# A change to a kernel

A Trainium2 kernel in raw Bass. Each change is traced through the code before it is run; then its result is given, and at the end why.

## The inputs

From the reference program:

~~~python
D_MODEL = 1024
BATCH = 1
SEQ = 256
DEPTH = 2
HEAD_DIM = 64
ROPE_THETA = 10000.0
NORM_EPS = 1e-6
MOBA_HEADS = 8
MOBA_BLOCK = 256
MOBA_TOPK = 3
MOBA_Q_CHUNK = 128
MOBA_WIDTH = MOBA_HEADS * HEAD_DIM
RET_HEADS = 4
RET_QK_DIM = 64
RET_V_DIM = 128
RET_CHUNK = 128
RET_THETA = 10000.0
RET_QK_WIDTH = RET_HEADS * RET_QK_DIM
RET_V_WIDTH = RET_HEADS * RET_V_DIM
EVEN_IN_WIDTH = 3 * MOBA_WIDTH + 2 * RET_QK_WIDTH + 2 * RET_V_WIDTH
EVEN_MIX_WIDTH = MOBA_WIDTH + RET_V_WIDTH
DIL_HEADS = D_MODEL // HEAD_DIM
DIL_PATTERNS = ((128, 1), (512, 4), (2048, 16))
DIL_BLOCK = 128
ODD_IN_WIDTH = 3 * DIL_HEADS * HEAD_DIM
ODD_MIX_WIDTH = DIL_HEADS * HEAD_DIM
MOE_GROUPS = 4
MOE_EXPERTS_PER_GROUP = 8
MOE_EXPERTS = MOE_GROUPS * MOE_EXPERTS_PER_GROUP
MOE_TOPK = 2
MOE_HIDDEN = D_MODEL // 2
MOE_ROW_BLOCK = 128
kernel_name = 'hybrid_moba_retnet_dilated_hmoe'
_drawn_inputs = setup_inputs
def setup_inputs(seed: int = 0) -> dict:
    key = jax.random.key(seed)
    ks = jax.random.split(key, 17)
    n_even = (DEPTH + 1) // 2
    n_odd = DEPTH // 2
    def dense(k, shape, fan_in):
        return jax.random.normal(k, shape, jnp.float32) * (fan_in ** -0.5)
    def gain(k, shape):
        return 1.0 + 0.02 * jax.random.normal(k, shape, jnp.float32)
    return {
        'x': jax.random.normal(ks[0], (BATCH, SEQ, D_MODEL), jnp.float32),
        'mix_norm_even': gain(ks[1], (n_even, D_MODEL)),
        'w_in_even': dense(ks[2], (n_even, D_MODEL, EVEN_IN_WIDTH), D_MODEL),
        'w_out_even': dense(ks[3], (n_even, EVEN_MIX_WIDTH, D_MODEL), EVEN_MIX_WIDTH),
        'mix_norm_odd': gain(ks[4], (n_odd, D_MODEL)),
        'w_in_odd': dense(ks[5], (n_odd, D_MODEL, ODD_IN_WIDTH), D_MODEL),
        'w_out_odd': dense(ks[6], (n_odd, ODD_MIX_WIDTH, D_MODEL), ODD_MIX_WIDTH),
        'ffn_norm': gain(ks[7], (DEPTH, D_MODEL)),
        'w_router_group': dense(ks[8], (DEPTH, D_MODEL, MOE_GROUPS), D_MODEL),
        'b_router_group': 0.01 * jax.random.normal(ks[9], (DEPTH, MOE_GROUPS), jnp.float32),
        'w_router_expert': dense(ks[10], (DEPTH, D_MODEL, MOE_EXPERTS), D_MODEL),
        'b_router_expert': 0.01 * jax.random.normal(ks[11], (DEPTH, MOE_EXPERTS), jnp.float32),
        'w_expert_gate': dense(ks[12], (DEPTH, MOE_EXPERTS, D_MODEL, MOE_HIDDEN), D_MODEL),
        'w_expert_up': dense(ks[13], (DEPTH, MOE_EXPERTS, D_MODEL, MOE_HIDDEN), D_MODEL),
        'w_expert_down': dense(ks[14], (DEPTH, MOE_EXPERTS, MOE_HIDDEN, D_MODEL), MOE_HIDDEN),
        'final_norm': gain(ks[15], (D_MODEL,)),
    }
def setup_inputs(seed=0):
    import zlib
    import numpy as np
    out = dict(_drawn_inputs(seed))
    spreads = {}
    factors = {'mix_norm_odd': 2.889,
     'b_router_group': 3.303,
     'b_router_expert': 3.07,
     'final_norm': 2.862}
    for name, (base, spread) in spreads.items():
        noise = np.random.default_rng([zlib.crc32(name.encode()), seed]).standard_normal(out[name].shape)
        drawn = base * np.exp(spread * noise) if base else spread * noise
        out[name] = jnp.asarray(drawn.astype(out[name].dtype))
    for name, factor in factors.items():
        out[name] = (out[name] * factor).astype(out[name].dtype)
    return out
~~~

## The kernel

This version passes the check below. Parts that the changes do not touch are left out, as marked.

~~~python
from contextlib import ExitStack
import numpy as np
import concourse.bass as bass
from concourse import mybir
F32 = mybir.dt.float32
F32R = mybir.dt.float32r
I32 = mybir.dt.int32
U32 = mybir.dt.uint32
ALU = mybir.AluOpType
ACT = mybir.ActivationFunctionType
AX = mybir.AxisListType
P = 128
D = 1024
SEQ = 256
T = SEQ // P
C = D // P
LAYERS = 2
HEAD = 64
NW = 6
HEADS = (8, 16)
RET = 4
# ... lines 22 to 28 stand in the diff
TURN_AT = (4, 6)
COPY_AT = (6, 8)
PARTS = 4
LAG = 3
EXPERTS = 32
# ... lines 34 to 36 left out
GROUPS_OF = EXPERTS // GE
# ... lines 38 to 45 left out
W_OUT_AT = (9, 10)
SPLIT_AT = 10
MIX_AT = 11
QUARTER = D // 4
# ... lines 50 to 52 left out
UNIT = 4096
# ... lines 54 to 62 left out
CONST_AT = {}
# ... lines 64 to 68 left out
def shape_constants():
    f = np.float32
    out = np.zeros((P, CONST_COLS), f)
    def put(name, a):
        at, w = CONST_AT[name]
# ... lines 74 to 91 left out
    half = HEAD // 2
# ... lines 93 to 111 left out
class Chain:
    def __init__(self, eng, sem, base=0):
        self.eng, self.sem, self.base, self.n = eng, sem, base, 0
    def link(self, ins):
        self.n += 1
        ins.then_inc(self.sem, 1)
# ... lines 118 to 122 left out
GATE_STEPS = 4
SILU_LINKS = 3
def build(nc, x, mix_even, w_in_even, w_out_even, mix_odd, w_in_odd, w_out_odd, ffn_norm,
# ... lines 126 to 129 left out
    with ExitStack() as ctx:
        def sb(name, shape, dt=F32):
            return ctx.enter_context(nc.sbuf_tensor(name, shape, dt))
        def sem(name):
            return ctx.enter_context(nc.semaphore(name))
        def sems(name, n):
            return [sem(f"{name}{i}") for i in range(n)]
        def sb_at(name, shape, offset, dt):
            return nc.alloc_sbuf_tensor_at(name, shape, dt, offset=offset)
        def next_place():
            return -(-nc.sbuf_base // 32) * 32
# ... lines 141 to 147 stand in the diff
        gains_rt = sb("gains_rt", [P, LAYERS, C])
        w_rt = sb("w_rt", [P, LAYERS, C, GROUPS + EXPERTS])
        b_rt = sb("b_rt", [P, LAYERS, GROUPS + EXPERTS])
        small = sb("small", [P, 320])
        idx_u = sb("idx_u", [P, 2 * T, 8], U32)
        rounds_i = sb("rounds_i", [P, LAYERS], I32)
        psum = [ctx.enter_context(nc.psum_tensor(f"bank{i}", [P, 512], F32)) for i in range(8)]
        def const(name, *shape):
            at, w = CONST_AT[name]
            if name in ("ret_cos", "mask0"):
                v = ring[:, HEADS_AT, UNIT - HEAD_CONSTS + at - KEPT_CONSTS:UNIT - HEAD_CONSTS + at - KEPT_CONSTS + w]
            elif name == "mask1":
                v = ring[:, HEADS_AT, UNIT - w:UNIT]
            elif name == "decay":
                v = ring[:, MIX_AT, UNIT - w:UNIT]
            else:
                v = cst[:, at:at + w]
# ... lines 165 to 168 left out
        xn_t = xn[:, :].rearrange("p (t d) -> p t d", t=T)
        h_c = h[:, :, :].rearrange("p t (q c) -> p t c q", c=C)
        h_runs = h[:, :, :].rearrange("p t (c q) -> p t c q", c=C)
# ... lines 172 to 178 stand in the diff
        w_high = [split[:, b, 0, :] for b in range(PARTS)]
        w_low = [split[:, b, 1, :] for b in range(PARTS)]
        qT = ring[:, QT_AT, 0:2048].rearrange("p (a s) -> p a s", a=8)
        kT = ring[:, KT_AT, :].rearrange("p (h s) -> p h s", h=16)
        probT = [xn[:, 384 * i:384 * i + 384] for i in range(4)]
        v_sb = ring[:, HEADS_AT, 0:2048].rearrange("p (t d) -> p t d", t=T)
        prob = [ring[:, HEADS_AT, 2048 + 384 * i:2048 + 384 * i + 384] for i in range(4)]
# ... lines 186 to 192 stand in the diff
        hid = scratch[:, 1664:1792]
        h_flat = h[:, :, :].rearrange("p t d -> p (t d)")
# ... lines 195 to 199 left out
        masked = scratch[:, 1280:1344].rearrange("p (t e) -> p t e", t=T)
        chosen = scratch[:, 1344:1472].rearrange("p (t c e) -> p t c e", t=T, c=2)
        lf = scratch[:, 1472:1536].rearrange("p (t e) -> p t e", t=T)
        gain_row = ring[:, 0, 0:D]
# ... lines 204 to 221 left out
        cnt = small[:, 316:318]
# ... lines 223 to 232 left out
        w_arrived = sems("w_arrived", 8)
# ... lines 234 to 242 left out
        rstd_ready = sem("rstd_ready")
        xn_ready = sem("xn_ready")
# ... lines 245 to 251 stand in the diff
        w_high_ready = sem("w_high_ready")
        w_low_ready = sem("w_low_ready")
# ... lines 254 to 265 left out
        den_ready = sems("den_ready", LAYERS)
        p_ready = sems("p_ready", LAYERS)
# ... lines 268 to 274 stand in the diff
        ret_pow = sem("ret_pow")
# ... lines 276 to 283 stand in the diff
        gexp_done = sem("gexp_done")
        assigned = sem("assigned")
# ... lines 286 to 293 stand in the diff
        gated_ready = sems("gated_ready", LAYERS)
        gated_turned = sems("gated_turned", LAYERS)
# ... lines 296 to 312 left out
        def turn_bank(ph, t, q):
            return psum[4 + 2 * t + q if ph % 2 == 0 else 2 * (1 - t) + q]
        def mix_bank(n, t):
            return psum[t if n == 0 else 6 + t]
        block = ctx.enter_context(nc.Block())
        @block.sync
        def _(sp):
# ... lines 320 to 322 left out
            def load_pair(l, row, k):
                unit = PAIR_AT[k]
                sp.dma_start(ring[:, unit, :], gate_rows[row]).then_inc(pair_arrived[l][k], 16)
                sp.dma_start(ring[:, unit + 1, :], up_rows[row]).then_inc(pair_arrived[l][k], 16)
            def load_down(l, row, b):
                sp.dma_start(ring[:, DOWN_AT[b], :], down_rows[row]).then_inc(down_arrived[l][b], 16)
            def load_first(l):
                for k in range(GE - 1):
                    if k == 2:
                        sp.wait_ge(proj_done[l], T * NW)
                        load_w_out(l, 1)
                    else:
                        sp.wait_ge(proj_done[l], 2 * T * (k + 1))
                    load_pair(l, l * EXPERTS + k, k)
                sp.wait_ge(s_done[l], n_items[l])
                if l == 0:
                    sp.wait_ge(ret_normed, T)
# ... lines 340 to 350 stand in the diff
            def next_down(l, free, expert, b):
                sp.wait_ge(down_done[l], free + 1)
                load_down(l, l * EXPERTS + expert, b)
            def load_rest(l, r):
                def step(e, at, k):
                    next_down(l, e, at + GE, k)
                    next_pair(l, e + AHEAD, at + (GE + AHEAD), (k + AHEAD) % GE)
                with sp.Fori(0, GROUPS_OF - 2) as g:
                    for k in range(GE):
                        step(r * EXPERTS + GE * g + k, GE * g + k, k)
                for e in range(EXPERTS - 2 * GE, EXPERTS - GE - AHEAD):
                    step(r * EXPERTS + e, e, e % GE)
            def load_across(l, r):
                for k in range(GE + AHEAD):
                    e = r * EXPERTS + k - (GE + AHEAD)
                    next_down(l, e, EXPERTS - AHEAD + k if k < AHEAD else k - AHEAD, (k - AHEAD) % GE)
                    next_pair(l, e + AHEAD, k, k % GE)
            def load_w_out(l, n):
                sp.dma_start(ring[:, W_OUT_AT[n], :].rearrange("p (c n) -> p c n", c=C),
                             w_out[l][0].rearrange("(c p) n -> p c n", p=P)[:, :, 512 * n:512 * n + 512])\
                  .then_inc(w_arrived[6 + n], 16)
            for t in range(T):
                sp.dma_start(h[:, t, :], x[0, P * t:P * t + P, :]).then_inc(x_loaded[t], 16)
                if t == 0:
                    sp.dma_start(cst[:, 0:P], consts[:, 0:P]).then_inc(const_loaded[0], 16)
            def load_gain(i, g):
# ... lines 377 to 379 left out
                else:
                    sp.dma_start(gains[:, i, :], g.rearrange("(p c) -> p c", c=C)).then_inc(gain_loaded[i], 16)
            load_gain(0, mix[0][0])
            more = None
            for l in range(LAYERS):
                w_in_v = w_in[l][0].rearrange("(c p) n -> p c n" if l else "(p c) n -> p c n", c=C)
                for j in range(NW):
                    if l:
                        sp.wait_ge(gate_up_done[l - 1], expert_no(more, GROUPS_OF - 1, j // 2) + 1)
                    b = BLOCKS[l][j]
                    block, source = ring[:, j, :].rearrange("p (c n) -> p c n", c=C), w_in_v[:, :, 512 * b:512 * b + 512]
                    if j == 0:
                        for i, begun in enumerate(w_begun):
                            part = slice(2 * i, 2 * i + 2)
                            sp.dma_start(block[:, part, :], source[:, part, :]).then_inc(begun, 16)
                        sp.dma_start(block[:, C // 2:, :], source[:, C // 2:, :]).then_inc(w_arrived[j], 16)
                        if l == 0:
                            sp.dma_start(cst[:, P:], consts[:, P:KEPT_CONSTS]).then_inc(const_loaded[1], 16)
                            for i, g in ((1, ffn_norm[0]), (3, ffn_norm[1])):
                                load_gain(i, g)
                    else:
                        sp.dma_start(block, source).then_inc(w_arrived[j], 16)
# ... lines 402 to 406 left out
                if l == 0:
                    for m in range(LAYERS):
                        for dst, src in ((w_rt[:, m, :, 0:GROUPS], w_group[m].rearrange("(c p) e -> p c e", c=C)),
# ... lines 410 to 412 left out
                            sp.dma_start(dst, src).then_inc(router_loaded, 16)
                        sp.dma_start(gains_rt[:, m, :], ffn_norm[m].rearrange("(c p) -> p c", c=C),
                                     allow_slow_non_contiguous=True).then_inc(router_loaded, 16)
                    load_gain(2, mix[1][0])
                if l:
                    first = CONST_AT["mask1"][0]
                    sp.wait_ge(down_done[l - 1], expert_no(more, GROUPS_OF - 1, 0) + 1)
                    sp.dma_start(const("mask1"), consts[:, first:first + 3 * P]).then_inc(const_loaded[3], 16)
                    sp.wait_ge(down_done[l - 1], expert_no(more, GROUPS_OF - 1, 1) + 1)
                load_w_out(l, 0)
# ... lines 423 to 429 stand in the diff
                        load_rest(l, r)
                        load_across(l, r + 1)
                load_rest(l, more)
                for e in range(EXPERTS - GE - AHEAD, EXPERTS - GE):
                    next_down(l, more * EXPERTS + e, e + GE, e % GE)
            for t in range(T):
                sp.wait_ge(out_ready[t], 1)
                sp.dma_start(out[0, P * t:P * t + P, :], xn_t[:, t, :]).then_inc(out_stored, 16)
            sp.wait_ge(out_stored, T * 16)
        @block.gpsimd
        def _(pool):
# ... lines 441 to 446 left out
            def gates(l):
                steps = 0
# ... lines 449 to 456 stand in the diff
                step(pool.tensor_tensor(weight[:, :, 0], by, const("ones")[:, 0:T], ALU.mult))
                step(pool.tensor_tensor(weight[:, :, 1], by, e, ALU.mult))
                step(pool.tensor_tensor(gterm[:], chosen, weight.unsqueeze(3).broadcast_to([P, T, 2, EXPERTS]),
                                        ALU.mult))
                step(pool.tensor_tensor(gate[:, :, 0:EXPERTS], gterm[:, :, 0, :], gterm[:, :, 1, :], ALU.add))
                assert steps == GATE_STEPS
            for l in range(LAYERS):
# ... lines 464 to 471 left out
                for m in range(HEADS[l]):
# ... lines 473 to 484 left out
        @block.scalar
# ... lines 486 to 492 stand in the diff
                               ACT.Square, accum_out=sq[:, t, half:half + 1]).then_inc(squared, 1)
            def copy_qkT(l, s):
                act.wait_ge(rot_turned[l], s + 1)
                j, t = divmod(s, T)
                src = psum[4 + s % 2][:, :].rearrange("p (a s) -> p a s", a=4)
                cols = slice(P * t, P * t + P)
# ... lines 499 to 502 left out
                if q_pairs:
                    a, n = q_pairs
                    last = act.copy(qT[:, a:a + n, cols], src[:, 0:n, :])
                if k_pairs:
# ... lines 507 to 510 left out
                    act.copy(kv[0:HEAD, a:a + n, 0, cols], src[0:HEAD, 4 - n:4, :])
                    last = act.copy(kv[HEAD:P, a:a + n, 1, cols], src[HEAD:P, 4 - n:4, :])
                last.then_inc(qkT_ready[l], 1)
            def exponentials(l, m):
                act.wait_ge(s_out[l], m + 1)
                b = prob[(n_ret[l] + m) % 4]
                for t, cols in ((0, slice(0, P)), (1, slice(P, 3 * P))):
                    last = act.activation(b[:, cols], b[:, cols], ACT.Exp, bias=negm[:, m, t:t + 1], scale=-1.0,
                                          accum_out=den[:, m, t:t + 1])
                last.then_inc(exp_done[l], 1)
            def copy_pT(l, m):
                act.wait_ge(p_turned[l], m + 1)
                if m >= 4:
                    act.wait_ge(pair_done[l], (m - 4) // 2 + 1)
# ... lines 525 to 531 stand in the diff
                    act.wait_ge(hid_ready[l], e)
                act.activation(eg, psum[6][:, 0:P], ACT.Exp, scale=-1.0)
                act.copy(gu, psum[6][:, 0:2 * P]).then_inc(gate_up_out[l], 1)
            def finish_expert(l, e):
                act.wait_ge(gated_turned[l], e + 1)
                act.copy(gatedT, psum[7][:, 0:SEQ]).then_inc(gatedT_ready[l], 1)
                act.wait_ge(down_done[l], e + 1)
                act.copy(y_sb, psum[4][:, 0:QUARTER]).then_inc(y_ready[l], 1)
# ... lines 540 to 548 left out
            def split_hT(l, q):
                for t in range(T):
                    act.wait_ge(h_turned, 4 * (2 * l) + 2 * q + t + 1)
                    act.copy(h_high[:, 4 * q:4 * q + 4, P * t:P * t + P],
                             turn_bank(2 * l, t, q)[:, :].rearrange("p (a s) -> p a s", a=4)).then_inc(h_high_ready, 1)
            def split_chunks(l, j, first_c, last_c):
                for c in range(first_c, last_c):
# ... lines 556 to 558 left out
                    elif c in (0, C // 2):
                        act.wait_ge(w_arrived[j], 16 * (l + 1))
# ... lines 561 to 568 left out
            def block_out(l, j):
                for t in range(T):
# ... lines 571 to 577 left out
                    else:
                        at = 512 * (j - (NW - 2))
                        act.activation(v_sb[:, t, at:at + 512], psum[s % 4][:, :], ACT.Copy,
                                       scale=rstd[:, t:t + 1]).then_inc(bank_out[l][s % 4], 1)
            for l in range(LAYERS):
# ... lines 583 to 610 left out
                for i in range(HEADS[l] + LAG + 4):
                    if i < HEADS[l]:
                        exponentials(l, i)
                    if 0 <= i - LAG < HEADS[l]:
                        copy_pT(l, i - LAG)
                    if 0 <= i - LAG - 3 < HEADS[l] and (i - LAG) % 2 == 0:
                        copy_oT(l, (i - LAG - 3) // 2)
# ... lines 618 to 636 stand in the diff
                for t in range(T):
                    if t:
                        act.wait_ge(rstd_ready, T * (2 * l + 1) + t + 1)
                        act.wait_ge(logits_done, T * l + t + 1)
                        act.activation(xn_c[:, t, :, :], h_c[:, t, :, :], ACT.Copy,
                                       scale=rstd[:, t:t + 1]).then_inc(xn_scaled, 1)
                    act.wait_ge(gmax_ready, T * l + t + 1)
# ... lines 644 to 653 stand in the diff
                        with act.Fori(0, GROUPS_OF - 1) as g:
                            group(l, r, g)
# ... lines 656 to 662 left out
                act.wait_ge(scattered[l], (more + 1) * EXPERTS)
                if l < LAYERS - 1:
                    for q in (0, 2):
                        act.copy(h[:, :, QUARTER * q:QUARTER * q + QUARTER], acc[q]).then_inc(h_even_back, 1)
                else:
# ... lines 668 to 675 left out
                    act.activation(xn_t[:, 0, :], xn_t[:, 0, :], ACT.Copy, scale=rstd[:, 0:1]).then_inc(out_ready[0], 1)
        @block.tensor
        def _(pe):
# ... lines 679 to 687 left out
            def project(l, j, first_c, last_c):
                for c in range(first_c, last_c):
                    u = C * j + c
                    pe.wait_ge(w_low_ready, l * NW * C + u + 1)
                    for t in range(T):
# ... lines 693 to 697 left out
                        high, low = h_high[:, c, P * t:P * t + P], h_low[:, c, P * t:P * t + P]
# ... lines 699 to 746 left out
            def values(l, a):
                pe.wait_ge(pT_ready[l], 2 * a + 2)
                if a >= 2:
                    pe.wait_ge(oT_ready[l], a - 1)
                bank = psum[4 + a % 2]
                for kt in range(T):
                    for m in (2 * a, 2 * a + 1):
                        lo = HEAD * (m % 2)
                        cols = slice(P * kt, SEQ)
                        pT = probT[m % 4][:, 0:SEQ] if kt == 0 else probT[m % 4][:, SEQ:SEQ + P]
                        last = pe.matmul(bank[lo:lo + HEAD, cols], v_sb[:, kt, HEAD * m:HEAD * m + HEAD], pT,
                                         start=(kt == 0), stop=(kt == T - 1), tile_position=(0, lo))
                last.then_inc(pair_done[l], 1)
# ... lines 760 to 814 left out
            def group(l, r, g, after):
                for k in range(GE):
# ... lines 817 to 825 left out
                    elif after:
# ... lines 827 to 848 stand in the diff
                    for c in range(4):
# ... lines 850 to 862 stand in the diff
                if q:
                    last.then_inc(logits_done, 1)
            pe.wait_ge(warm_ready, 1)
            keep_warm(2, ring[:, HEADS_AT, 0:512])
# ... lines 867 to 871 left out
            for l in range(LAYERS):
# ... lines 873 to 884 left out
                for i in range(n_items[l] + LAG + 3):
# ... lines 886 to 893 left out
                    if 0 <= m - LAG < HEADS[l]:
                        turn_p(l, m - LAG)
                    if 0 <= m - LAG - 2 < HEADS[l] and (m - LAG) % 2:
# ... lines 897 to 910 stand in the diff
                turn_mixed(l, 1, 0)
                mix_product(l, 1, 0, order[5:])
                pe.wait_ge(w_rt_ready, 1)
                mix_product(l, 1, 1, order[:2])
                turn_mixed(l, 0, 1)
                logits(l, 0, 0)
                mix_product(l, 1, 1, order[2:4])
                logits(l, 0, 1)
                logits(l, 1, 0)
                mix_product(l, 1, 1, order[4:])
# ... lines 921 to 937 left out
                for q in range(4):
# ... lines 939 to 945 stand in the diff
                        with pe.Fori(0, GROUPS_OF - 1) as g:
# ... lines 947 to 960 left out
        def _(dve):
            norm_link = Chain(dve, dve_norm).link
            def variance(ph, t, squares):
                one = slice(t, t + 1)
                dve.wait_ge(squared, 4 * ph + squares)
                norm_link(dve.tensor_tensor(sumsq[:, one], sq[:, t, 0:1], sq[:, t, 1:2], ALU.add))
                dve.tensor_scalar(var[:, one], sumsq[:, one], 1.0 / D, EPS, ALU.mult, ALU.add).then_inc(var_ready, 1)
            def inverse_root(ph, t):
                one, link = slice(t, t + 1), norm_link
# ... lines 970 to 972 left out
                link(dve.tensor_scalar(newt[:, one], newt[:, one], -0.5, 1.5, ALU.mult, ALU.add))
                if ph == 0:
                    link(dve.scalar_tensor_tensor(out=neg_rstd[:, one], in0=rstd[:, one], scalar=-1.0,
# ... lines 976 to 982 stand in the diff
                for t in range(T):
                    dve.wait_ge(h_high_ready, 4 * l + 2 * q + t + 1)
                    part = (slice(None), slice(4 * q, 4 * q + 4), slice(P * t, P * t + P))
                    dve.tensor_tensor(h_low[part], turn_bank(2 * l, t, q)[:, :].rearrange("p (a s) -> p a s", a=4),
                                      h_high[part], ALU.subtract).then_inc(hT_ready, 1)
            def split_chunks(l, j, first_c, last_c):
                for c in range(first_c, last_c):
                    u = C * j + c
                    dve.wait_ge(w_high_ready, l * NW * C + u + 1)
                    dve.scalar_tensor_tensor(out=w_low[u % PARTS], in0=ring[:, j, 512 * c:512 * c + 512],
                                             scalar=gains[:, 2 * l, c:c + 1], in1=w_high[u % PARTS],
                                             op0=ALU.mult, op1=ALU.subtract).then_inc(w_low_ready, 1)
            def swish(t, half, link):
# ... lines 996 to 1000 left out
            def turned_out(l, t, q):
                dve.wait_ge(h_turned, 4 * (2 * l + 1) + 2 * q + t + 1)
                dve.tensor_copy(hT[t][:, 4 * q:4 * q + 4, :],
                                turn_bank(2 * l + 1, t, q)[:, :].rearrange("p (a s) -> p a s", a=4)).then_inc(hT_last, 1)
            def rotate(l, s, link):
# ... lines 1006 to 1032 left out
                dve.tensor_tensor(rot[s % 3], rot[s % 3], rot_tmp, ALU.add).then_inc(rot_ready[l], 1)
# ... lines 1034 to 1056 left out
            def retention_step(m, link):
                if m in (2, 3):
# ... lines 1059 to 1067 left out
                    if t:
                        dve.tensor_scalar(rvar.rearrange("p (t h) -> p t h", t=T), rstat[:, :, :, 1], EPS, None,
                                          ALU.add).then_inc(ret_var, 1)
# ... lines 1071 to 1077 left out
                elif m in (6, 7):
                    t = m - 6
                    for n in range(RET):
                        at = RET * t + n
# ... lines 1082 to 1085 left out
            def route(l, t, link):
                dve.wait_ge(logits_done, T * l + t + 1)
# ... lines 1088 to 1109 left out
                link(dve.tensor_tensor(chosen[:, t, :, :],
                                       const("iota")[:, 0:EXPERTS].unsqueeze(1).broadcast_to([P, 2, EXPERTS]),
                                       pair.unsqueeze(2).broadcast_to([P, 2, EXPERTS]), ALU.is_equal))
                dve.tensor_tensor(asg[:, t, :], chosen[:, t, 0, :], chosen[:, t, 1, :], ALU.add)\
                   .then_inc(assigned, 1)
            def places(l, link):
                dve.wait_ge(gexp_done, T * (l + 1))
                by = gv[:, 8:10]
                link(dve.scalar_tensor_tensor(out=by, in0=gv[:, 4:6], scalar=1.0, in1=gv[:, 2:4],
                                              op0=ALU.add, op1=ALU.mult))
                dve.reciprocal(by, by).then_inc(first_gates, 1)
                dve.wait_ge(counts_done, l + 1)
# ... lines 1122 to 1128 stand in the diff
                                              in1=asg[:], op0=ALU.add, op1=ALU.mult))
            def choose_slots(l, no, first_expert):
# ... lines 1131 to 1179 left out
            dve.memset(ring[:, HEADS_AT, 0:512], 0.0).then_inc(warm_ready, 1)
            norm_link(dve.memset(lg, -FAR))
            for l in range(LAYERS):
# ... lines 1183 to 1209 left out
                if l == 0:
                    dve.wait_ge(router_loaded, 5 * LAYERS * 16)
                    for m in range(LAYERS):
                        last = dve.tensor_tensor(w_rt[:, m, :, :], w_rt[:, m, :, :],
                                                 gains_rt[:, m, :].unsqueeze(2).broadcast_to([P, C, GROUPS + EXPERTS]),
                                                 ALU.mult)
                    last.then_inc(w_rt_ready, 1)
# ... lines 1217 to 1236 stand in the diff
                        turned_out(l, t, 1)
# ... lines 1238 to 1244 stand in the diff
                columns(l, 0)
# ... lines 1246 to 1257 stand in the diff
                        def next_round():
                            dve.tensor_scalar(posm[:, :, 0:EXPERTS], posm[:, :, 0:EXPERTS], -float(SLOTS), None,
                                              ALU.add).then_inc(round_begun[l], 1)
# ... lines 1261 to 1270 left out
                dve.wait_ge(scattered[l], (more + 1) * EXPERTS)
# ... lines 1272 to 1277 left out
            for q in (2, 3, 0, 1):
                if q < 2:
                    dve.wait_ge(squared, squares + T * (q + 1))
                cols = slice(QUARTER * q, QUARTER * q + QUARTER)
# ... lines 1282 to 1285 left out
            dve.tensor_scalar(var, sumsq, 1.0 / D, EPS, ALU.mult, ALU.add).then_inc(var_ready, T)
# ... lines 1287 to 1293 left out
            dve.tensor_scalar(xn_t[:, 1, :], xn_t[:, 1, :], rstd[:, 1:2], None, ALU.mult).then_inc(out_ready[1], 1)
# ... lines 1295 to 1312 left out
~~~

## The check

Each version is built for the chip and then run in the instruction-level simulator with its race detector on. The run must end, and the outputs must be finite and agree with the reference within bounds. A version can fail by a data race, a semaphore race, a deadlock, NaN or inf, wrong values, a read of memory that it has not written, or a refusal by the build. The simulator fills memory that was never written with NaN and refuses most reads of bytes that still belong to an earlier tile.

## Change 1, to the kernel above

~~~diff
--- before.py
+++ after.py
@@ -22,7 +22,11 @@
 ROTATED = (3, 4)
 BLOCKS = ((0, 1, 3, 5, 2, 4), (0, 1, 2, 3, 4, 5))
 MIX_ORDER = ((0, 1, 4, 5, 6, 7, 2, 3), tuple(range(D // P)))
-MIX_EARLY = ({1: (0,), 2: (1,), 3: (4, 5)}, {1: (0,), 2: (1,), 3: (2, 3)})
+MIX_EARLY = {1: (0,), 2: (1,), 3: (2, 3)}
+MIX_PARTS = 3
+MIX_TURNS = ((0, 0), (0, 1), (0, 2), (0, 3), (0, 4), (1, 0), (0, 5), (1, 1), (0, 6), (1, 2), (0, 7), (1, 3),
+             (1, 4), (1, 5), (1, 6), (1, 7))
+MIX_TURN = {at: i for i, at in enumerate(MIX_TURNS)}
 LOGITS_AT = 5
 RG = 3
 ROTATE_AT = (4, 6)
@@ -141,7 +145,9 @@
         ring_at = next_place()
         ring = sb("ring", [P, UNITS, UNIT])
         h = sb("h", [P, T, D])
+        xn_at = next_place()
         xn = sb("xn", [P, T * D])
+        scratch_at = next_place()
         scratch = sb("scratch", [P, 1792])
         cst = sb("cst", [P, KEPT_CONSTS])
         gains = sb("gains", [P, 2 * LAYERS, C])
@@ -172,7 +178,16 @@
         xn_c = xn[:, :].rearrange("p (t c q) -> p t c q", t=T, c=C)
         rot = [xn[:, 512 * i:512 * i + 512] for i in range(3)]
         rot_tmp = xn[:, 1536:2048]
-        oT = ring[:, MIX_AT, 0:2048].rearrange("p (c s) -> p c s", c=C)
+        o_high = sb_at("o_high", [P, C, SEQ], ring_at + 4 * MIX_AT * UNIT, F32R)
+        o_low = sb_at("o_low", [P, C, SEQ], ring_at + 4 * (MIX_AT * UNIT + 2048), F32R)
+        mix_low = [sb_at(f"mix_low{n}", [P, C, 512], ring_at + 4 * W_OUT_AT[n] * UNIT, F32R) for n in range(2)]
+        mix_parts = sb_at("mix_parts", [P, MIX_PARTS, 512], scratch_at, F32R)
+        mix_first = sb_at("mix_first", [P, C // 2, 512], xn_at, F32R)
+        mix_last = sb_at("mix_last", [P, C // 2, 512], ring_at + 4 * W_OUT_AT[0] * UNIT, F32R)
+        def mix_high(n, i):
+            if n == 0:
+                return mix_parts[:, i % MIX_PARTS, :]
+            return mix_first[:, i, :] if i < C // 2 else mix_last[:, i - C // 2, :]
         h_low = sb_at("h_low", [P, C, SEQ], ring_at + 4 * MIX_AT * UNIT, F32R)
         h_high = sb_at("h_high", [P, C, SEQ], ring_at + 4 * (QT_AT * UNIT + 2048), F32R)
         split = sb_at("split", [P, PARTS, 2, 512], ring_at + 4 * SPLIT_AT * UNIT, F32R)
@@ -186,7 +201,7 @@
         rg = ring[:, KT_AT, 3072:4096].rearrange("p (t d) -> p t d", t=T)
         o_ret = ring[:, MIX_AT, 2048:3072].rearrange("p (t d) -> p t d", t=T)
         xT = scratch[:, 0:1024].rearrange("p (c s) -> p c s", c=C)
-        hT = [xT, xn[:, D:2 * D].rearrange("p (c s) -> p c s", c=C)]
+        hT = [xT, ring[:, W_OUT_AT[0], 2048:2048 + D].rearrange("p (c s) -> p c s", c=C)]
         onehot = scratch[:, 1024:1280].rearrange("p (t k s) -> p t k s", t=T, k=GE)
         eg = scratch[:, 1280:1408]
         gu = scratch[:, 1408:1664]
@@ -245,7 +260,7 @@
         xn_scaled = sem("xn_scaled")
         h_turned = sem("h_turned")
         hT_ready = sem("hT_ready")
-        hT_copied = sems("hT_copied", LAYERS)
+        hT_copied = sem("hT_copied")
         hT_last = sem("hT_last")
         w_rt_ready = sem("w_rt_ready")
         h_high_ready = sem("h_high_ready")
@@ -268,7 +283,13 @@
         p_turned = sems("p_turned", LAYERS)
         pT_ready = sems("pT_ready", LAYERS)
         pair_done = sems("pair_done", LAYERS)
+        oT_high = sem("oT_high")
         oT_ready = sems("oT_ready", LAYERS)
+        retT_high = sem("retT_high")
+        mix_high_ready = sem("mix_high_ready")
+        mix_low_ready = sem("mix_low_ready")
+        mix_part_used = sem("mix_part_used")
+        mix_xn_used = sem("mix_xn_used")
         ret_ready = sem("ret_ready")
         ret_done = sem("ret_done")
         ret_var = sem("ret_var")
@@ -276,8 +297,8 @@
         ret_normed = sem("ret_normed")
         ret_turned = sem("ret_turned")
         retT_ready = sem("retT_ready")
-        mixed = sems("mixed", LAYERS)
-        mix_added = sems("mix_added", LAYERS)
+        mixed = sem("mixed")
+        mix_added = sem("mix_added")
         dve_attn = sems("dve_attn", LAYERS)
         logits_done = sem("logits_done")
         gmax_ready = sem("gmax_ready")
@@ -286,8 +307,8 @@
         counts_done = sem("counts_done")
         pos_done = sem("pos_done")
         first_gates = sem("first_gates")
-        gate_steps = sems("gate_steps", LAYERS)
-        rounds_ready = sems("rounds_ready", LAYERS)
+        gate_steps = sem("gate_steps")
+        rounds_ready = sem("rounds_ready")
         round_begun = sems("round_begun", LAYERS)
         dve_route = sems("dve_route", LAYERS)
         onehot_ready = sems("onehot_ready", LAYERS)
@@ -340,11 +361,11 @@
                 load_pair(l, l * EXPERTS + GE - 1, GE - 1)
                 sp.wait_ge(pair_done[l], HEADS[l] // 2)
                 load_down(l, l * EXPERTS, 0)
-                sp.wait_ge(mixed[l], T)
-                load_down(l, l * EXPERTS + 1, 1)
-                sp.wait_ge(mixed[l], T * 2)
+                sp.wait_ge(mixed, 2 * T * l + T * 2)
                 for k in range(2, GE):
                     load_down(l, l * EXPERTS + k, k)
+                sp.wait_ge(logits_done, T * (l + 1))
+                load_down(l, l * EXPERTS + 1, 1)
             def next_pair(l, free, expert, k):
                 sp.wait_ge(gate_up_done[l], free + 1)
                 load_pair(l, l * EXPERTS + expert, k)
@@ -423,7 +444,7 @@
                 load_first(l)
                 for e in range(AHEAD):
                     next_pair(l, e, e + GE, e)
-                sp.wait_ge(rounds_ready[l], 1)
+                sp.wait_ge(rounds_ready, l + 1)
                 more = sp.value_load(rounds_i[0:1, l:l + 1], min_val=0, max_val=MAX_ROUNDS - 1)
                 with sp.If(more > 0):
                     with sp.Fori(0, more) as r:
@@ -449,8 +470,8 @@
                 def step(ins):
                     nonlocal steps
                     steps += 1
-                    ins.then_inc(gate_steps[l], 1)
-                    pool.wait_ge(gate_steps[l], steps)
+                    ins.then_inc(gate_steps, 1)
+                    pool.wait_ge(gate_steps, GATE_STEPS * l + steps)
                 e, by = gv[:, 4:6], gv[:, 8:10]
                 weight = gv[:, 10:14].rearrange("p (t c) -> p t c", t=T)
                 pool.wait_ge(first_gates, l + 1)
@@ -486,7 +507,7 @@
         def _(act):
             def square(ph, t, half):
                 if ph % 2:
-                    unused = mix_bank(1, t)[:, :] if half else xn_t[:, 0, 512 * t:512 * t + 512]
+                    unused = mix_bank(1, t)[:, :] if half else scratch[:, 1024:1536]
                 else:
                     unused = xn_t[:, t, 512 * half:512 * half + 512]
                 act.activation(unused, h[:, t, 512 * half:512 * half + 512],
@@ -525,7 +546,18 @@
                 act.copy(probT[m % 4], psum[2 + m % 2][:, 0:3 * P]).then_inc(pT_ready[l], 1)
             def copy_oT(l, a):
                 act.wait_ge(pair_done[l], a + 1)
-                act.copy(oT[:, a, :], psum[4 + a % 2][:, 0:SEQ]).then_inc(oT_ready[l], 1)
+                act.copy(o_high[:, a, :], psum[4 + a % 2][:, 0:SEQ]).then_inc(oT_high, 1)
+            def split_mix(l, n, i):
+                c = MIX_ORDER[l][i]
+                if i == 0:
+                    act.wait_ge(w_arrived[6 + n], 16 * (l + 1))
+                if n == 0 and i >= MIX_PARTS:
+                    act.wait_ge(mix_part_used, l * (C - MIX_PARTS) + i - MIX_PARTS + 1)
+                if n and i == 0:
+                    act.wait_ge(pair_done[l], HEADS[l] // 2)
+                if n and i == C // 2:
+                    act.wait_ge(mixed, 2 * T * l + T)
+                act.copy(mix_high(n, i), ring[:, W_OUT_AT[n], 512 * c:512 * c + 512]).then_inc(mix_high_ready, 1)
             def silu_inputs(l, e, first=False):
                 act.wait_ge(gate_up_done[l], e + 1)
                 if not first:
@@ -618,19 +650,23 @@
                     if l == 0 and i == HEADS[l] + 2:
                         for t in range(T):
                             act.wait_ge(ret_turned, t + 1)
-                            act.copy(oT[:, 4:8, P * t:P * t + P],
-                                     psum[6 + t][:, :].rearrange("p (a s) -> p a s", a=4)).then_inc(retT_ready, 1)
+                            act.copy(o_high[:, 4:8, P * t:P * t + P],
+                                     psum[6 + t][:, :].rearrange("p (a s) -> p a s", a=4)).then_inc(retT_high, 1)
+                    if 0 <= i - HEADS[l] < MIX_PARTS:
+                        split_mix(l, *MIX_TURNS[i - HEADS[l]])
+                for at in MIX_TURNS[MIX_PARTS:]:
+                    split_mix(l, *at)
                 def turned_out(t, q):
                     act.wait_ge(h_turned, 4 * (2 * l + 1) + 2 * q + t + 1)
                     act.copy(hT[t][:, 4 * q:4 * q + 4, :],
-                             turn_bank(2 * l + 1, t, q)[:, :].rearrange("p (a s) -> p a s", a=4)).then_inc(hT_copied[l], 1)
+                             turn_bank(2 * l + 1, t, q)[:, :].rearrange("p (a s) -> p a s", a=4)).then_inc(hT_copied, 1)
                 for t in range(T):
-                    act.wait_ge(mix_added[l], t + 1)
+                    act.wait_ge(mix_added, 2 * T * l + t + 1)
                     square(2 * l + 1, t, 0)
                 for t in range(T):
                     turned_out(t, 0)
                 for t in range(T):
-                    act.wait_ge(mix_added[l], T + t + 1)
+                    act.wait_ge(mix_added, 2 * T * l + T + t + 1)
                     square(2 * l + 1, t, 1)
                     if t == 0:
                         turned_out(0, 1)
@@ -644,10 +680,10 @@
                     act.activation(expg[:, t, :], lg[:, t, 0:GROUPS], ACT.Exp, bias=gv[:, t:t + 1],
                                    accum_out=gv[:, 2 + t:3 + t])
                     act.activation(gv[:, 4 + t:5 + t], gv[:, 6 + t:7 + t], ACT.Exp).then_inc(gexp_done, 1)
-                act.wait_ge(gate_steps[l], GATE_STEPS)
+                act.wait_ge(gate_steps, GATE_STEPS * (l + 1))
                 for k in range(AHEAD):
                     silu_inputs(l, k, first=(k == 0))
-                act.wait_ge(rounds_ready[l], 1)
+                act.wait_ge(rounds_ready, l + 1)
                 more = act.value_load(rounds_i[0:1, l:l + 1], min_val=0, max_val=MAX_ROUNDS - 1)
                 with act.If(more > 0):
                     with act.Fori(0, more) as r:
@@ -827,22 +863,32 @@
                         gate_up(l, *after, k - (GE - AHEAD))
                     if k == GE - AHEAD - 1 and after:
                         gather(l, group_no(*after))
-            def mix_product(l, n, t, features=range(C)):
-                for c in features:
-                    last = pe.matmul(mix_bank(n, t)[:, :], oT[:, c, P * t:P * t + P],
-                                     ring[:, W_OUT_AT[n], 512 * c:512 * c + 512],
-                                     start=(c == MIX_ORDER[l][0]), stop=(c == MIX_ORDER[l][-1]))
-                if c == MIX_ORDER[l][-1]:
-                    last.then_inc(mixed[l], 1)
-            def mix_early(l, features):
-                pe.wait_ge(w_arrived[6], 16 * (l + 1))
-                for c in features:
+            def mix_product(l, n, t, places):
+                for i in places:
+                    c = MIX_ORDER[l][i]
+                    if n == 0 or t == 0:
+                        pe.wait_ge(mix_low_ready, len(MIX_TURNS) * l + MIX_TURN[n, i] + 1)
+                    cols = slice(P * t, P * t + P)
+                    high, low = o_high[:, c, cols], o_low[:, (c + C // 2) % C, cols]
+                    out = mix_bank(n, t)[:, :]
+                    pe.matmul(out, high, mix_high(n, i), start=(i == 0), stop=False)
+                    pe.matmul(out, low, mix_high(n, i), start=False, stop=False)
+                    last = pe.matmul(out, high, mix_low[n][:, c, :], start=False, stop=(i == C - 1))
+                    if (n, t) == (0, 1) and i < C - MIX_PARTS:
+                        last.then_inc(mix_part_used, 1)
+                    if (n, t, i) == (1, 1, 1):
+                        last.then_inc(mix_xn_used, 1)
+                    if i == C - 1:
+                        last.then_inc(mixed, 1)
+            def mix_both(l, places):
+                for i in places:
+                    c = MIX_ORDER[l][i]
                     if c < HEADS[l] // 2:
                         pe.wait_ge(oT_ready[l], c + 1)
                     else:
                         pe.wait_ge(retT_ready, T)
                     for t in range(T):
-                        mix_product(l, 0, t, (c,))
+                        mix_product(l, 0, t, (i,))
             def turn_retained():
                 for t in range(T):
                     pe.wait_ge(ret_normed, t + 1)
@@ -850,13 +896,13 @@
                         last = pe.transpose(psum[6 + t][:, P * c:P * c + P], o_ret[:, t, P * c:P * c + P], ident)
                     last.then_inc(ret_turned, 1)
             def turn_mixed(l, t, q):
-                pe.wait_ge(mix_added[l], T * q + t + 1)
+                pe.wait_ge(mix_added, 2 * T * l + T * q + t + 1)
                 turn_part(2 * l + 1, t, q)
             def logits(l, t, q):
                 if (t, q) == (1, 1):
                     pe.wait_ge(hT_last, l + 1)
                 else:
-                    pe.wait_ge(hT_copied[l], 2 * q + t + 1)
+                    pe.wait_ge(hT_copied, (2 * T - 1) * l + 2 * q + t + 1)
                 for c in range(4 * q, 4 * q + 4):
                     last = pe.matmul(psum[4 + t][:, 0:36], hT[t][:, c, :],
                                      w_rt[:, l, c, :], start=(c == 0), stop=(c == C - 1))
@@ -897,14 +943,12 @@
                         values(l, (m - LAG - 2) // 2)
                     if l == 0 and m == HEADS[l] + 2:
                         turn_retained()
-                    if m - HEADS[l] in MIX_EARLY[l]:
+                    if m - HEADS[l] in MIX_EARLY:
                         if m == HEADS[l] + 1:
                             pe.wait_ge(s_out[l], HEADS[l])
-                        mix_early(l, MIX_EARLY[l][m - HEADS[l]])
-                early = sum(MIX_EARLY[l].values(), ())
-                mix_early(l, MIX_ORDER[l][len(early):])
-                order = MIX_ORDER[l]
-                pe.wait_ge(w_arrived[7], 16 * (l + 1))
+                        mix_both(l, MIX_EARLY[m - HEADS[l]])
+                order = range(C)
+                mix_both(l, order[sum(map(len, MIX_EARLY.values())):])
                 mix_product(l, 1, 0, order[:3])
                 turn_mixed(l, 0, 0)
                 mix_product(l, 1, 0, order[3:5])
@@ -939,7 +983,7 @@
                     start_sums(q)
                 for k in range(2, AHEAD):
                     gate_up(l, 0, 0, k)
-                pe.wait_ge(rounds_ready[l], 1)
+                pe.wait_ge(rounds_ready, l + 1)
                 more = pe.value_load(rounds_i[0:1, l:l + 1], min_val=0, max_val=MAX_ROUNDS - 1)
                 with pe.If(more > 0):
                     with pe.Fori(0, more) as r:
@@ -976,7 +1020,8 @@
                                                   in1=newt[:, one], op0=ALU.mult, op1=ALU.mult))
                 dve.tensor_tensor(rstd[:, one], rstd[:, one], newt[:, one], ALU.mult).then_inc(rstd_ready, 1)
                 dve.wait_ge(rstd_ready, T * ph + t + 1)
-            def scale_rows(t):
+            def scale_rows(l, t):
+                dve.wait_ge(mix_xn_used, l + 1)
                 dve.tensor_scalar(xn_c[:, t, :, :], h[:, t, :].rearrange("p (q c) -> p c q", c=C),
                                   rstd[:, t:t + 1], None, ALU.mult).then_inc(xn_ready, 1)
             def split_columns(l, q):
@@ -1122,7 +1167,7 @@
                 link(dve.reduce_max(cnt[:, 0:1], psum[4][:, 0:32], AX.X))
                 link(dve.tensor_scalar(limhit[:], const("limits"), cnt[:, 0:1], None, ALU.is_lt))
                 link(dve.reduce_sum(cnt[:, 1:2], limhit[:], AX.X))
-                dve.tensor_copy(rounds_i[:, l:l + 1], cnt[:, 1:2]).then_inc(rounds_ready[l], 1)
+                dve.tensor_copy(rounds_i[:, l:l + 1], cnt[:, 1:2]).then_inc(rounds_ready, 1)
                 dve.wait_ge(pos_done, l + 1)
                 link(dve.scalar_tensor_tensor(out=posm[:, :, 0:EXPERTS],
                                               in0=psum[6][:, 0:64].rearrange("p (t e) -> p t e", t=T), scalar=1.0,
@@ -1217,20 +1262,46 @@
                 dve.wait_ge(const_loaded[2 + l], (3 if l == 0 else 1) * 16)
                 for n in range(n_ret[l]):
                     decayed(n)
-                for m in range(HEADS[l] + 1):
+                def low_mix(n, i):
+                    c = MIX_ORDER[l][i]
+                    dve.wait_ge(mix_high_ready, len(MIX_TURNS) * l + MIX_TURN[n, i] + 1)
+                    dve.tensor_tensor(mix_low[n][:, c, :], ring[:, W_OUT_AT[n], 512 * c:512 * c + 512], mix_high(n, i),
+                                      ALU.subtract).then_inc(mix_low_ready, 1)
+                def low_oT(a):
+                    dve.wait_ge(oT_high, l * HEADS[0] // 2 + a + 1)
+                    dve.tensor_tensor(o_low[:, (a + C // 2) % C, :], psum[4 + a % 2][:, 0:SEQ], o_high[:, a, :],
+                                      ALU.subtract).then_inc(oT_ready[l], 1)
+                for m in range(HEADS[l] + LAG + 4):
                     if m < HEADS[l]:
                         head_max(l, m)
-                    if m:
+                    if 0 < m <= HEADS[l]:
                         head_sum(l, m - 1, link)
-                    if l == 0:
+                    if l == 0 and m <= HEADS[l]:
                         retention_step(m, link)
+                    a, odd = divmod(m - LAG - 4, 2)
+                    if a >= 0 and not odd:
+                        low_oT(a)
+                    if l == 0 and m == HEADS[l] + 3:
+                        for t in range(T):
+                            dve.wait_ge(retT_high, t + 1)
+                            dve.tensor_tensor(o_low[:, 0:4, P * t:P * t + P],
+                                              psum[6 + t][:, :].rearrange("p (a s) -> p a s", a=4),
+                                              o_high[:, 4:8, P * t:P * t + P], ALU.subtract).then_inc(retT_ready, 1)
+                    if 0 <= m - HEADS[l] - 1 < MIX_PARTS:
+                        low_mix(*MIX_TURNS[m - HEADS[l] - 1])
+                for at in MIX_TURNS[MIX_PARTS:-4]:
+                    low_mix(*at)
                 route_link = Chain(dve, dve_route[l]).link
                 def add_mixed(n, t):
-                    dve.wait_ge(mixed[l], 2 * n + t + 1)
+                    dve.wait_ge(mixed, 2 * T * l + 2 * n + t + 1)
                     hv = h[:, t, 512 * n:512 * n + 512]
-                    dve.tensor_tensor(hv, hv, mix_bank(n, t)[:, :], ALU.add).then_inc(mix_added[l], 1)
+                    dve.tensor_tensor(hv, hv, mix_bank(n, t)[:, :], ALU.add).then_inc(mix_added, 1)
+                late = MIX_TURNS[-4:]
                 for t in range(T):
                     add_mixed(0, t)
+                    low_mix(*late[t])
+                for at in late[T:]:
+                    low_mix(*at)
                 for t in range(T):
                     add_mixed(1, t)
                     if t:
@@ -1238,7 +1309,7 @@
                     variance(2 * l + 1, t, 3 + t)
                     inverse_root(2 * l + 1, t)
                     if t == 0:
-                        scale_rows(t)
+                        scale_rows(l, t)
                     route(l, t, route_link)
                 places(l, route_link)
                 choose_slots(l, 0, 0)
@@ -1246,12 +1317,12 @@
                 dve.wait_ge(sums_begun, l + 1)
                 for k in range(2):
                     hidden(l, k, k, first=(k == 0))
-                dve.wait_ge(gate_steps[l], GATE_STEPS)
+                dve.wait_ge(gate_steps, GATE_STEPS * (l + 1))
                 for k in range(AHEAD):
                     gate_slots(l, k, k)
                 for k in range(2, AHEAD):
                     hidden(l, k, k)
-                dve.wait_ge(rounds_ready[l], 1)
+                dve.wait_ge(rounds_ready, l + 1)
                 more = dve.value_load(rounds_i[0:1, l:l + 1], min_val=0, max_val=MAX_ROUNDS - 1)
                 with dve.If(more > 0):
                     with dve.Fori(0, more) as r:
~~~

### Trace

1. Hunks in order.
- Constants: `MIX_EARLY` becomes one dict of places; `MIX_PARTS = 3`, `MIX_TURNS` (16 pairs) and `MIX_TURN` are new.
- Allocation: `xn_at` and `scratch_at` are recorded.
- Views: `oT` goes; `o_high`, `o_low`, `mix_low`, `mix_parts`, `mix_first`, `mix_last` are F32R aliases of ring, scratch and xn. `hT[1]` moves to `W_OUT_AT[0]`.
- Semaphores: six per-layer pairs merge into `hT_copied`, `mixed`, `mix_added`, `gate_steps`, `rounds_ready` and others; `oT_high`, `retT_high`, `mix_high_ready`, `mix_low_ready`, `mix_part_used`, `mix_xn_used` are new.
- SP: the load of down slot 1 moves behind `logits_done`.
- Pool: `gate_steps` counts across layers.
- ACT: `square` dumps into scratch; `copy_oT` writes `o_high`; `split_mix` runs three times in the head loop and 13 times after it.
- PE: `mix_product` issues three matmuls per place, gated by `mix_low_ready`; `mix_both` replaces `mix_early`.
- DVE: `scale_rows` waits `mix_xn_used`; the head loop grows to `HEADS[l] + LAG + 4` with `low_oT`, the retention low part and `low_mix`; the add phase holds the last four `low_mix`.

2. Sizes of the aliases. `o_high` and `o_low` take 8 x 256 = 2048 words each, filling unit `MIX_AT` exactly. `mix_parts` takes 3 x 512 = 1536 of scratch's 1792 words. `mix_first` takes 4 x 512 = 2048, all of xn. `mix_last` takes 2048 words at the start of unit `W_OUT_AT[0]`, and `hT[1]` words 2048 to 3071 of it. Every alias stays inside its owner.

3. Does `o_low` overwrite `o_ret` or `decay` early? Chunk `a` goes to `(a + 4) % 8`, so layer 0 heads 0 to 3 land in words 3072 to 4095, past `o_ret` (2048 to 3071). The retention low part lands on `o_ret`, but only after `dve.wait_ge(retT_high, t + 1)`. Both t are not waited at once: for t = 0 the write covers columns 0:128 of chunks 0 to 3, while `turn_retained` for t = 1 may still read `o_ret` words 512 to 1023, which lie in chunks 2 and 3. ACT waits `ret_turned` once per t, so the write for t = 0 has no printed wait on the t = 1 transposes. That is a possible race, kept for later. The `decay` reads are made by `decayed(n)`, issued before the loop on the same DVE, though its body is left out.

4. PSUM banks 4 and 5. ACT reads bank `4 + a % 2` and increments `oT_high`; DVE reads it after `dve.wait_ge(oT_high, l * HEADS[0] // 2 + a + 1)`; `values(l, a)` waits `oT_ready[l]` to reach `a - 1`, now incremented by DVE. For layer 1, the base is 16-independent: 1 x 8 // 2 = 4, the number of layer 0 copies. The two readers and the next writer are ordered, as the Trainium skill's page on PSUM requires for a bank and quadrant.

5. Head loop of layer 0, HEADS = 8, LAG = 3. Indices for ACT: `copy_oT(l, (i - LAG - 3) // 2)` under `(i - LAG) % 2 == 0` gives i = 7, 9, 11, 13 for a = 0, 1, 2, 3. For PE: `values(l, (m - LAG - 2) // 2)` under `(m - LAG) % 2` gives m = 6, 8, 10, 12 for a = 0, 1, 2, 3. For DVE: `divmod(m - LAG - 4, 2)` gives `low_oT` at m = 7, 9, 11, 13. Early trips close: `low_oT(0)` at DVE m = 7 needs `values(0)` at PE m = 6.

6. The first early products. PE m = 9 runs place 0 and needs `mix_low_ready` at 1. ACT issues turn 0 at i = 8 (`0 <= i - HEADS[l] < MIX_PARTS`), DVE its low part at m = 9. DVE m = 9 first does `low_oT(1)`, which needs ACT i = 9 and `values(1)` at PE m = 8, already issued. PE m = 10 runs place 1, needs 2: ACT turn 1 at i = 9, DVE m = 10. `values(2)` and `turn_retained()` precede it on PE. These close.

7. PE m = 11: `MIX_EARLY[3]` is `(2, 3)`. Place 2 is c = 4 in layer 0 and needs `retT_ready` at 2. ACT i = 10 copies after `ret_turned`, raised at PE m = 10. DVE m = 11 first runs `low_oT(2)`, which needs ACT i = 11 and `values(2)` at PE m = 10; that is met. Then the retention low part and turn 2 run, so `mix_low_ready` reaches 3 and place 2 goes through.

8. Place 3 in the same call. The wait is `pe.wait_ge(mix_low_ready, len(MIX_TURNS) * l + MIX_TURN[n, i] + 1)`; `MIX_TURNS[3]` is `(0, 3)`, so it demands 4. Can turn 3 be produced? On ACT the loop issues only turns 0, 1 and 2, at i = 8, 9, 10. Turn 3 comes from `for at in MIX_TURNS[MIX_PARTS:]`, after the whole loop. The loop still contains `copy_oT(l, 3)` at i = 13, which does `act.wait_ge(pair_done[l], a + 1)` with value 4.

9. The fourth `pair_done[0]` comes from `values(0, 3)`, at PE m = 12, one trip later. PE is in order and stands in trip 11 at the wait for 4. DVE shows the same cycle: `low_oT(3)` at m = 13 stands before `for at in MIX_TURNS[MIX_PARTS:-4]`, and waits `oT_high` at 4 from the blocked `copy_oT`. So PE waits for DVE turn 3, which waits for ACT turn 3 behind `copy_oT(3)`, which waits for PE trip 12.

10. Could left-out lines break the cycle? How PE derives `m` from `i` is left out, but 11 precedes 12 under any rising m, and both conditions are printed in terms of that `m`. The lines from `copy_oT` through the ACT tail are printed contiguously, as is the DVE loop. Only `low_mix` increments `mix_low_ready`, and it does so in turn order. In the old code, m = 11 waited only for `retT_ready` and `w_arrived[6]`, so no such cycle existed.

11. Remaining places, briefly. `mixed` counts 4 per layer (two n, two t), matching `2 * T * l`. `hT_copied` counts 3 per layer, matching `2 * T - 1`. `gate_steps` counts 4 per layer. `mix_part_used` counts 5 per layer, matching `C - MIX_PARTS`. Those sums close.

12. Correction of step 3: for t = 0, `o_low[:, 0:4, 0:128]` occupies words 0:128 of each chunk, so chunks 2 and 3 do cover `o_ret` t = 1 words. PE's transposes for t = 1 follow t = 0 at once, while DVE comes after an ACT copy, its m = 11 place and a wait for `copy_oT(2)` at ACT i = 11. ACT waits both `ret_turned` values in trip 10 before i = 11, and `low_oT(2)` precedes the retention part on DVE. So the t = 1 reads are ordered through `oT_high` at 3, and this suspicion closes.

13. Weighing: the cycle of steps 8 and 9 is certain on every schedule, in layer 0, before any mix output is added. No printed line yields an earlier race or a refusal. The forecast is a deadlock among PE, ACT and DVE at place 3 of the early mix product.

Verdict before the run: it deadlocks (chance of passing: 3 in 100).

### Result

The version deadlocked.

~~~text
DeadlockException: Deadlock detected!
simulate(): machine quiescent with 38 timeline(s) still parked — deadlock:
  core 0 I-1077: parked on SemWait { wait: SyncWait { sync_type: semaphore, id: 190, ant_name: Some("pair_done0"), wait_mode: sem_ge_imm, wait_value: Some(4), wait_reg: None }, receive_overhead_ns: 8 }
  core 0 I-107: parked on SemWait { wait: SyncWait { sync_type: semaphore, id: 190, ant_name: Some("pair_done0"), wait_mode: sem_ge_imm, wait_value: Some(4), wait_reg: None }, receive_overhead_ns: 0 }
  core 0 I-2474: parked on SemWait { wait: SyncWait { sync_type: semaphore, id: 197, ant_name: Some("mix_low_ready"), wait_mode: sem_ge_imm, wait_value: Some(4), wait_reg: None }, receive_overhead_ns: 29 }
[cut]
~~~

## Trying a fix

Steps 8 and 9 found this. Their PE wait for 4 is I-2474 on `mix_low_ready`; I-1077 and I-107 wait for 4 on `pair_done0`, one of them in `copy_oT`. `MIX_EARLY` asks for place 3, yet only `MIX_PARTS` turns run inside the loops, so place 3 belongs after them.

~~~diff
--- before.py
+++ after.py
@@ -23,5 +23,5 @@
 BLOCKS = ((0, 1, 3, 5, 2, 4), (0, 1, 2, 3, 4, 5))
 MIX_ORDER = ((0, 1, 4, 5, 6, 7, 2, 3), tuple(range(D // P)))
-MIX_EARLY = {1: (0,), 2: (1,), 3: (2, 3)}
+MIX_EARLY = {1: (0,), 2: (1,), 3: (2,)}
 MIX_PARTS = 3
 MIX_TURNS = ((0, 0), (0, 1), (0, 2), (0, 3), (0, 4), (1, 0), (0, 5), (1, 1), (0, 6), (1, 2), (0, 7), (1, 3),
~~~

PE trip `HEADS[l] + 3` now needs only turn 2, and `order[sum(map(len, MIX_EARLY.values())):]` starts at place 3, so each place still runs once. `values(l, 3)` in layer 0 and `values(l, 7)` in layer 1 precede it. Turn 3 reuses part 0 after place 0 has raised `mix_part_used`. The later waits appear acyclic. The risk is a race or a space conflict in lines left out, or the numbers of the new split, which the deadlock hid. Chance of passing: 80 in 100.

The patched version failed with a data race.

~~~text
RaceCondition: Single-core race (core 0)
WRITE(scratch) without proper synchronization with prior op WRITE(scratch) which is Activation instruction #123, but this WRITE is only synchronized with Activation instructions through #119.
Prior Instruction I-1100 : ACT Activation wait:S[mix_added]>=1 out=[dt.float32@scratch_set+1024:[[1792, 128], [1, 512]], dt.float32@small_set+88:[[320, 128], [1, 1]]] in=[dt.float32@h_set:[[2048, 128], [1, 512]], 0, 1, 0] func=ActivationFunctionType.Square  update:S[squared]++1
Current Instruction I-1102 : ACT Activation wait:S[mix_added]>=2 out=[dt.float32@scratch_set+1024:[[1792, 128], [1, 512]], dt.float32@small_set+90:[[320, 128], [1, 1]]] in=[dt.float32@h_set+1024:[[2048, 128], [1, 512]], 0, 1, 0] func=ActivationFunctionType.Square  update:S[squared]++1
~~~

### A second try, on top of the first

The first deadlock is gone: the run reaches the squares of the mix phase, and a fault it hid shows. I-1100 and I-1102 are ACT `Square` instructions at `mix_added` 1 and 2. Both write 512 words from `scratch` word 1024, yet the second is synchronized only through ACT #119, not #123. The change replaced the disjoint `xn_t[:, 0, 512 * t:512 * t + 512]` by one range for both t. Neither `mix_added` increment follows a square, so those waits do not order the two writes. A second free range is wanting: `scratch` has 768 words from 1024, the words below hold `xT`, and `xn` holds `mix_first`. A repair has to complete the first square before the second. `squared` counts four per phase, as `variance` reads it, so the t = 1 square needs 4 * (2 * l + 1) + 1. Second-half squares have a bank each.

~~~diff
--- before.py
+++ after.py
@@ -663,4 +663,6 @@
                 for t in range(T):
                     act.wait_ge(mix_added, 2 * T * l + t + 1)
+                    if t:
+                        act.wait_ge(squared, 4 * (2 * l + 1) + t)
                     square(2 * l + 1, t, 0)
                 for t in range(T):
~~~

The wait is for 5 in layer 0 and 13 in layer 1, each reached by the t = 0 square that ACT has already issued, so it orders both writes and cannot form a cycle with another engine. Later `squared` increments of ACT follow it. The count rests on four per phase, which `variance` uses too. What remains is a further race, or wrong values from the F32R split, in code the earlier faults hid. Chance of passing: 77 in 100.

The patched version passed the check.

The passing run confirms both cures together; the first hunk did not pass alone, the second was not run alone, and the patched version was not run on a chip. The first patch takes place 3 out of the early product; the second gives up the overlap of the two first-half squares. Try 2's "A second free range is wanting" is false: `mix_last` ends at word 2047 of unit `W_OUT_AT[0]` and `hT[1]` at 3071, so words 3072 to 4095, one 512-word half per t, would serve as well, as far as the printed lines show. By then ACT has waited for `mixed` at `2 * T * l + T` in `split_mix`, so PE no longer reads `mix_low[0]` there. A repair thus need not complete the first square before the second.

## Why change 1 failed

A wait is never met if its increment stands behind a wait on a later instruction of the waiting engine. The rule comes from the code: each engine runs its own stream in order. Before the change, PE trip 11 of layer 0 waited for `w_arrived[6]` and `retT_ready`, and for no part made by the tails of the ACT and DVE loops. A chip would hang too (not run); the Trainium skill's page on debugging hangs lists unsatisfiable semaphore waits.

The second fault has another rule: for the check, two ACT instructions that write the same bytes need a wait or an explicit drain that puts the second after the first one's completion, directly or through another engine, even where nobody reads the bytes. No printed line reads what the squares leave in `scratch`, so on a chip the order of these two writes would not by itself change the outputs; the added wait does order them. The run with only the first patch shows that the check asks for this between two ACT instructions. Before the change no such wait was needed, since each t had 512 words of its own.

The trace in hindsight. The forecast of a deadlock was right, and steps 8 and 9 decided it. Two side counts are false. Step 1: "six per-layer pairs merge"; the diff merges five, `hT_copied`, `mixed`, `mix_added`, `gate_steps` and `rounds_ready`, with no others. Step 3: "layer 0 heads 0 to 3"; `a` counts pairs, so these are heads 0 to 7. Step 12 rightly corrects step 3's race suspicion. Step 1 also names the new dump of `square`, "ACT: `square` dumps into scratch", but no later step compares its range for the two values of t, and there the second fault lay. The sums of step 11 agree with the run of the patched version, which passed through both layers.

To carry over. When a change makes early products wait on parts produced by other engines' loops, compare how many parts those loops issue before a wait on the consumer's later work with how many places the early schedule uses. Here three were issued and four were needed. When it moves a throwaway output, check also that the new range still differs between instructions with no wait between them.
